# Padding slots in the expert row gather: out-of-range indices skipped by a bounds check instead of clamped, with the row buffer zeroed beforehand

A Trainium2 kernel in raw Bass, reviewed for correctness before it was run.

## The reference

~~~python
import jax, jax.numpy as jnp
from jax import lax
import numpy as np
D_MODEL = 1024
BATCH = 1
SEQ = 512
DEPTH = 1
CHUNK = 64
MEM_LEN = 256
MIX_DIM = D_MODEL
GLA_HEADS = 4
GLA_DV = MIX_DIM // 2 // GLA_HEADS
GLA_DK = GLA_DV // 2
GLA_GATE_RANK = 16
GLA_TAU = 16.0
SB_HEADS = 8
SB_HD = MIX_DIM // 2 // SB_HEADS
SB_BLOCK = 128
MEM_HEADS = 4
MEM_HD = D_MODEL // MEM_HEADS
N_EXPERTS = 32
TOP_K = 4
D_EXPERT = D_MODEL
SWIGLU_LIMIT = 7.0
SWIGLU_ALPHA = 1.702
EXPERT_BLOCK = 128
EPS = 1e-5
Q_G = GLA_HEADS * GLA_DK
V_G = GLA_HEADS * GLA_DV
SB_W = SB_HEADS * SB_HD
IN_SPLITS = (Q_G, Q_G, V_G, GLA_GATE_RANK, V_G, SB_W, SB_W, SB_W)
IN_DIM = sum(IN_SPLITS)
IN_OFFSETS = tuple(int(v) for v in np.cumsum(IN_SPLITS)[:-1])
kernel_name = "hybrid_gla_stickbreak_moe_block"
def rmsnorm(x, g):
    xf = x.astype(jnp.float32)
    y = xf * lax.rsqrt(jnp.mean(xf * xf, axis=-1, keepdims=True) + EPS)
    return (y * g.astype(jnp.float32)).astype(x.dtype)
def gla_group(q, k, v, log_a):
    B, S, H, dk = q.shape
    dv = v.shape[-1]
    nc = S // CHUNK
    qc = q.reshape(B, nc, CHUNK, H, dk)
    kc = k.astype(jnp.float32).reshape(B, nc, CHUNK, H, dk)
    vc = v.astype(jnp.float32).reshape(B, nc, CHUNK, H, dv)
    G = jnp.cumsum(log_a.astype(jnp.float32).reshape(B, nc, CHUNK, H, dk), axis=2)
    G_end = G[:, :, -1]
    k_dec = kc * jnp.exp(G_end[:, :, None] - G)
    U = jnp.einsum('bnshd,bnshv->bnhdv', k_dec, vc)
    decay = jnp.exp(G_end)
    def step(state, inp):
        d, u = inp
        state = d[..., None] * state + u
        return state, state
    init = jnp.zeros((B, H, dk, dv), jnp.float32)
    _, states = lax.scan(step, init, (jnp.moveaxis(decay, 1, 0), jnp.moveaxis(U, 1, 0)))
    states = jnp.moveaxis(states, 0, 1)
    o = jnp.einsum('bnthd,bnhdv->bnthv', qc.astype(jnp.float32), states)
    return o.reshape(B, S, H, dv).astype(q.dtype)
def stick_breaking_group(q, k, v):
    B, S, H, d = q.shape
    scale = d ** -0.5
    outs = []
    for i in range(S // SB_BLOCK):
        t0 = i * SB_BLOCK
        L = t0 + SB_BLOCK
        qb = q[:, t0:L]
        kb = k[:, :L]
        vb = v[:, :L].astype(jnp.float32)
        z = jnp.einsum('bthd,bshd->bhts', qb, kb).astype(jnp.float32) * scale
        t_pos = t0 + jnp.arange(SB_BLOCK)
        s_pos = jnp.arange(L)
        mask = s_pos[None, :] < t_pos[:, None]
        log_1mb = jnp.where(mask, jax.nn.log_sigmoid(-z), 0.0)
        suffix = lax.cumsum(log_1mb, axis=3, reverse=True) - log_1mb
        A = jnp.where(mask, jnp.exp(jax.nn.log_sigmoid(z) + suffix), 0.0)
        outs.append(jnp.einsum('bhts,bshd->bthd', A, vb))
    return jnp.concatenate(outs, axis=1).astype(q.dtype)
def memory_cross_attention(hq, m, w_mq, w_mk, w_mv, w_mo):
    B, S, _ = hq.shape
    M = m.shape[1]
    q = (hq @ w_mq).reshape(B, S, MEM_HEADS, MEM_HD)
    k = (m @ w_mk).reshape(B, M, MEM_HEADS, MEM_HD)
    v = (m @ w_mv).reshape(B, M, MEM_HEADS, MEM_HD)
    s = jnp.einsum('bthd,bmhd->bhtm', q, k).astype(jnp.float32) * (MEM_HD ** -0.5)
    p = jax.nn.softmax(s, axis=-1).astype(v.dtype)
    o = jnp.einsum('bhtm,bmhd->bthd', p, v).reshape(B, S, MEM_HEADS * MEM_HD)
    return o @ w_mo
def moe_ffn(h, w_router, b_router, w_gu, b_gu, w_down, b_down):
    B, S, D = h.shape
    N = B * S
    hf = h.reshape(N, D)
    logits = (hf @ w_router + b_router).astype(jnp.float32)
    top_vals, top_idx = lax.top_k(logits, TOP_K)
    gates = jax.nn.softmax(top_vals, axis=-1).astype(h.dtype)
    NK = N * TOP_K
    flat_e = top_idx.reshape(NK).astype(jnp.int32)
    flat_w = gates.reshape(NK)
    flat_tok = jnp.repeat(jnp.arange(N, dtype=jnp.int32), TOP_K)
    order = jnp.argsort(flat_e)
    sorted_e = flat_e[order]
    counts = jnp.bincount(flat_e, length=N_EXPERTS).astype(jnp.int32)
    padded = ((counts + EXPERT_BLOCK - 1) // EXPERT_BLOCK) * EXPERT_BLOCK
    pad_end = jnp.cumsum(padded)
    pad_start = pad_end - padded
    start = jnp.cumsum(counts) - counts
    rank = jnp.arange(NK, dtype=jnp.int32) - start[sorted_e]
    dest = pad_start[sorted_e] + rank
    n_blocks = -(-(NK + N_EXPERTS * (EXPERT_BLOCK - 1)) // EXPERT_BLOCK)
    M = n_blocks * EXPERT_BLOCK
    slot_tok = jnp.full((M,), N, jnp.int32).at[dest].set(flat_tok[order])
    slot_w = jnp.zeros((M,), h.dtype).at[dest].set(flat_w[order])
    block_start = jnp.arange(n_blocks, dtype=jnp.int32) * EXPERT_BLOCK
    block_expert = jnp.minimum(jnp.sum(block_start[:, None] >= pad_end[None, :], axis=1), N_EXPERTS - 1).astype(jnp.int32)
    h_pad = jnp.concatenate([hf, jnp.zeros((1, D), hf.dtype)], axis=0)
    xs = h_pad[slot_tok].reshape(n_blocks, EXPERT_BLOCK, D)
    def expert_block(args):
        xb, e = args
        gu = xb @ w_gu[e] + b_gu[e]
        gate, lin = gu[:, :D_EXPERT], gu[:, D_EXPERT:]
        gate = jnp.minimum(gate, SWIGLU_LIMIT)
        lin = jnp.clip(lin, -SWIGLU_LIMIT, SWIGLU_LIMIT)
        act = (lin + 1.0) * (gate * jax.nn.sigmoid(SWIGLU_ALPHA * gate))
        return act @ w_down[e] + b_down[e]
    ys = lax.map(expert_block, (xs, block_expert)).reshape(M, D) * slot_w[:, None]
    out = jax.ops.segment_sum(ys, slot_tok, num_segments=N + 1)[:N]
    return out.reshape(B, S, D)
def setup_inputs(seed: int = 0) -> dict:
    key = jax.random.key(seed)
    ks = jax.random.split(key, 24)
    def nrm(k, shape, scale):
        return jax.random.normal(k, shape, jnp.float32) * scale
    def gain(k, shape):
        return 1.0 + 0.05 * jax.random.normal(k, shape, jnp.float32)
    L = DEPTH
    return {
        'x': nrm(ks[0], (BATCH, SEQ, D_MODEL), 1.0),
        'mem': nrm(ks[1], (BATCH, MEM_LEN, D_MODEL), 1.0),
        'g_mix': gain(ks[2], (L, D_MODEL)),
        'w_in': nrm(ks[3], (L, D_MODEL, IN_DIM), D_MODEL ** -0.5),
        'w_gla_gate': nrm(ks[4], (L, GLA_GATE_RANK, Q_G), GLA_GATE_RANK ** -0.5),
        'b_gla_gate': nrm(ks[5], (L, Q_G), 0.5),
        'g_gla_head': gain(ks[6], (L, GLA_DV)),
        'w_out': nrm(ks[7], (L, MIX_DIM, D_MODEL), MIX_DIM ** -0.5),
        'g_mem_q': gain(ks[8], (L, D_MODEL)),
        'g_mem_kv': gain(ks[9], (L, D_MODEL)),
        'w_mq': nrm(ks[10], (L, D_MODEL, MEM_HEADS * MEM_HD), D_MODEL ** -0.5),
        'w_mk': nrm(ks[11], (L, D_MODEL, MEM_HEADS * MEM_HD), D_MODEL ** -0.5),
        'w_mv': nrm(ks[12], (L, D_MODEL, MEM_HEADS * MEM_HD), D_MODEL ** -0.5),
        'w_mo': nrm(ks[13], (L, MEM_HEADS * MEM_HD, D_MODEL), (MEM_HEADS * MEM_HD) ** -0.5),
        'g_ffn': gain(ks[14], (L, D_MODEL)),
        'w_router': nrm(ks[15], (L, D_MODEL, N_EXPERTS), D_MODEL ** -0.5),
        'b_router': nrm(ks[16], (L, N_EXPERTS), 0.01),
        'w_gu': nrm(ks[17], (L, N_EXPERTS, D_MODEL, 2 * D_EXPERT), D_MODEL ** -0.5),
        'b_gu': nrm(ks[18], (L, N_EXPERTS, 2 * D_EXPERT), 0.02),
        'w_down': nrm(ks[19], (L, N_EXPERTS, D_EXPERT, D_MODEL), D_EXPERT ** -0.5),
        'b_down': nrm(ks[20], (L, N_EXPERTS, D_MODEL), 0.02),
        'g_final': gain(ks[21], (D_MODEL,)),
    }
def reference(x, mem, g_mix, w_in, w_gla_gate, b_gla_gate, g_gla_head, w_out,
              g_mem_q, g_mem_kv, w_mq, w_mk, w_mv, w_mo,
              g_ffn, w_router, b_router, w_gu, b_gu, w_down, b_down, g_final):
    B, S, _ = x.shape
    for l in range(DEPTH):
        h = rmsnorm(x, g_mix[l])
        proj = h @ w_in[l]
        qg, kg, vg, glr, rg, qs, ks_, vs = jnp.split(proj, IN_OFFSETS, axis=-1)
        log_a = jax.nn.log_sigmoid((glr @ w_gla_gate[l] + b_gla_gate[l]).astype(jnp.float32)) / GLA_TAU
        o_gla = gla_group(qg.reshape(B, S, GLA_HEADS, GLA_DK) * (GLA_DK ** -0.5),
                          kg.reshape(B, S, GLA_HEADS, GLA_DK),
                          vg.reshape(B, S, GLA_HEADS, GLA_DV),
                          log_a.reshape(B, S, GLA_HEADS, GLA_DK))
        o_gla = rmsnorm(o_gla, g_gla_head[l]).reshape(B, S, V_G) * jax.nn.silu(rg)
        o_sb = stick_breaking_group(qs.reshape(B, S, SB_HEADS, SB_HD),
                                    ks_.reshape(B, S, SB_HEADS, SB_HD),
                                    vs.reshape(B, S, SB_HEADS, SB_HD)).reshape(B, S, SB_W)
        x = x + jnp.concatenate([o_gla, o_sb], axis=-1) @ w_out[l]
        x = x + memory_cross_attention(rmsnorm(x, g_mem_q[l]), rmsnorm(mem, g_mem_kv[l]),
                                       w_mq[l], w_mk[l], w_mv[l], w_mo[l])
        x = x + moe_ffn(rmsnorm(x, g_ffn[l]), w_router[l], b_router[l],
                        w_gu[l], b_gu[l], w_down[l], b_down[l])
    return rmsnorm(x, g_final)
_drawn_inputs = setup_inputs
def setup_inputs(seed=0):
    import zlib
    import numpy as np
    out = dict(_drawn_inputs(seed))
    spreads = {}
    factors = {'b_gu': 5.846, 'b_down': 6.682}
    for name, (base, spread) in spreads.items():
        noise = np.random.default_rng([zlib.crc32(name.encode()), seed]).standard_normal(out[name].shape)
        drawn = base * np.exp(spread * noise) if base else spread * noise
        out[name] = __import__('jax').numpy.asarray(drawn.astype(out[name].dtype))
    for name, factor in factors.items():
        out[name] = (out[name] * factor).astype(out[name].dtype)
    return out
~~~

## The kernel before

This version passed the check below.

Parts that the change does not touch are left out, as marked.

~~~python
from contextlib import ExitStack
import numpy as np
import concourse.bass as bass
from concourse import mybir
F32 = mybir.dt.float32
F32R = mybir.dt.float32r
I32 = mybir.dt.int32
U32 = mybir.dt.uint32
ALU = mybir.AluOpType
ACT = mybir.ActivationFunctionType
AX = mybir.AxisListType
P = 128
T = 512
TT = T // P
D = 1024
KT = D // P
M = 256
MT_ = M // P
EPS = 1e-5
GLA_CHUNK = 64
N_CHUNKS = T // GLA_CHUNK
TAU = 16.0
SB_HEADS = 8
MEM_HEADS = 4
E = 32
K = 4
C = 80
CS = 64
CX = 32
CP = CS + CX
STATIC = 2
BIG = 16
BASE_PAIRS = (E - STATIC) // 2
OVER_BLOCKS = (T - CS) // CS
MORE = 32
MAX_ITEMS = E + MORE
MAX_PAIRS = (MAX_ITEMS - STATIC) // 2
COLS = MAX_ITEMS
PADS = C
LIMIT = 7.0
ALPHA = 1.702
QG, KG, VG, GLR, RG, QS, KS, VS = 0, 256, 512, 1024, 1040, 1552, 2064, 2576
# ... lines 43 to 58 left out
PAIRS = SB_HEADS // 2
FILL = [
# ... lines 61 to 65 left out
BETWEEN = [("U", 2), ("U", 3)]
ACT_FILL = {("qg", 1), ("gs", 0), ("gs", 1), ("gend",), ("vg", 1), ("vg", 2)}
ROUTE = [
# ... lines 69 to 74 left out
ATTEND = [("pT", 0), ("pT", 1), ("oc", 0), ("pT", 2), ("pT", 3), ("oc", 1), ("oc", 2), ("oc", 3)]
FINAL = [(0, 0, D), (1, 0, D), (2, 0, D), (3, 0, 512), (3, 512, D)]
# ... lines 77 to 129 left out
SB_SEG = [(0, 0, 0), (1, 0, 512), (2, 0, 896), (2, 256, 1152)]
SB_COLS = 1280
def build(nc, x, mem, g_mix, w_in, w_gla_gate, b_gla_gate, g_gla_head, w_out, g_mem_q, g_mem_kv,
          w_mq, w_mk, w_mv, w_mo, g_ffn, w_router, b_router, w_gu, b_gu, w_down, b_down, g_final, out):
    plan = plan_banks()
    rows_dram = nc.dram_tensor("rows_scratch", [T, D], F32).ap()
    acc_dram = nc.dram_tensor("acc_scratch", [T + PADS, D], F32).ap()
    with ExitStack() as ctx:
        def sb(name, shape, dt=F32):
            return ctx.enter_context(nc.sbuf_tensor(name, shape, dt))
        def sem(name):
            return ctx.enter_context(nc.semaphore(name))
# ... lines 142 to 145 left out
        X = sb("X", [P, TT, D])
        A = sb("A", [P, 4096])
        h_at = nc.sbuf_base
        H = sb("H", [P, KT, T])
        mix_at = nc.sbuf_base
        MIX = sb("MIX", [P, KT, T])
# ... lines 152 to 158 left out
        QGb = sb("QGb", [P, 1024])
        KDb = sb("KDb", [P, 1024])
        tab_at = nc.sbuf_base
        w_glr_r = sb("w_glr_split", [P, KT, 32], F32R)
# ... lines 163 to 189 left out
        silu_t = [scratch[:, a:a + 512] for a in (7232, 5120)]
        glrT = KDb[0:33, 0:512]
        kd = KDb[:, :].rearrange("p (i c) -> p i c", i=TT)
        vg = VGb[:, :].rearrange("p (i c) -> p i c", i=TT)
        og = VGb[:, :].rearrange("p (i h d) -> p i h d", i=TT, h=4)
# ... lines 195 to 200 left out
        kmT = RGb[:, :].rearrange("p (k m) -> p k m", k=KT)
        vm = STb[:, :].rearrange("p (i d) -> p i d", i=MT_)
        qmT = A[:, :].rearrange("p (j t) -> p j t", j=8)
        probs = scratch[:, 0:4096].rearrange("p (i h m) -> p i h m", i=TT, h=MEM_HEADS)
        probsT = scratch[:, 4096:8192].rearrange("p (h m t) -> p h m t", h=MEM_HEADS, m=MT_)
        neg_max = QGb[:, 0:16]
        row_sum = QGb[:, 16:32]
        w_rt = QGb[:, 32:32 + KT * E].rearrange("p (k e) -> p k e", k=KT)
        logits = QGb[:, 320:448].rearrange("p (i e) -> p i e", i=TT)
        top_v = QGb[:, 448:480].rearrange("p (i k) -> p i k", i=TT)
        top_i = QGb[:, 480:512].rearrange("p (i k) -> p i k", i=TT)
        top_f = QGb[:, 512:528].rearrange("p (i k) -> p i k", i=TT)
        gate4 = QGb[:, 528:544].rearrange("p (i k) -> p i k", i=TT)
        pick_rank = QGb[:, 544:560]
        gsum = QGb[:, 608:612]
        tok_less = QGb[:, 612:616]
        iota_e = QGb[:, 616:648]
        iota_o = QGb[:, 648:648 + 32]
        picks = QGb[:, 680:808].rearrange("p (i e) -> p i e", i=TT)
        picks_upto = QGb[:, 808:936].rearrange("p (i e) -> p i e", i=TT)
        count = QGb[:, 936:968]
        neg_v0 = QGb[:, 968:972]
        pad_row = QGb[:, 972:973]
        neg_slot = QGb[:, 973:974]
        b_rt = QGb[:, 976:1008]
        h3T = [RGb[:, 1024 * b:1024 * b + 1024].rearrange("p (k t) -> p k t", k=KT) for b in range(2)]
        pick_rhs = STb[:, 0:16 * 3 * E].rearrange("p (n c) -> p n c", n=16)
        onehot = pick_rhs[:, :, 0:E]
        in_slot = [a[:, 384 * b:384 * b + K * C].rearrange("p (n c) -> p n c", n=K)
                   for a in (VSb, RGb) for b in range(2)]
        oh_rank = VSb[:, 768:896].rearrange("p (n e) -> p n e", n=K)
        gate_e = VSb[:, 896:1024].rearrange("p (i e) -> p i e", i=TT)
        gates_T = STb[P - E:P, 1536:2048]
        bias_rows = H[P - E:P, 6:8, :].rearrange("p a b -> p (a b)")
        no_rows = H[0:P - E, 6:8, :].rearrange("p a b -> p (a b)")
        no_gates = STb[0:P - E, 1536:2048]
        sums = [QGb[:, 320 + 48 * b:368 + 48 * b] for b in range(2)]
        over_m = VSb[:, 0:1024].rearrange("p (a b) -> p a b", a=MORE)
        over_e = QGb[:, 0:32]
        over_before = QGb[:, 32:64]
        over_upto = QGb[:, 64:96]
        item_e = QGb[:, 96:128]
        half_total = QGb[:, 128:129]
        pairs_f = QGb[:, 129:130]
        keys = [QGb[:, 130 + 32 * b:162 + 32 * b] for b in range(3)]
        by_count = QGb[:, 226:258]
        cap = QGb[:, 258:290]
        pair_less = QGb[:, 290:306]
        by_count_e = QGb[:, 416:448]
        excess = QGb[:, 680:712]
        pick_block = QGb[:, 712:728]
        pick_item = QGb[:, 728:744]
        pick_slot = QGb[:, 744:760]
        pick_has = QGb[:, 760:776]
        pick_cap = QGb[:, 776:792]
        pick_past = QGb[:, 792:808]
        oh_over = RGb[:, 1536:2048].rearrange("p (n e) -> p n e", n=16)
        over_slot = RGb[:, 0:16 * C].rearrange("p (n c) -> p n c", n=16)
        acc_f = KDb[0:C, COLS:2 * COLS]
        extra_row = KDb[0:C - CS, 2 * COLS:3 * COLS].bitcast(I32)
        src_row = KDb[0:C, 3 * COLS:4 * COLS].bitcast(I32)
        src_f = KDb[0:C, 4 * COLS:5 * COLS]
        item_expert = KDb[:, 320:320 + MAX_ITEMS].bitcast(I32)
        item_col = KDb[:, 384:384 + MAX_ITEMS].bitcast(I32)
        pairs_less_1_i = KDb[:, 448:449].bitcast(I32)
        gather_idx = KDb[0:C, 449:450].bitcast(I32)
        scatter_idx = KDb[0:C - CS, 450:451].bitcast(I32)
        col_row = [KDb[:, 600 + 4 * n:604 + 4 * n] for n in range(2)]
        gate_col, tok_col, extra_gate = [[a[:, n:n + 1] for a in col_row] for n in range(3)]
        bias_col = [KDb[:, 456 + 16 * n:472 + 16 * n] for n in range(2)]
        iota_c = KDb[:, 488:488 + C]
        bonus = KDb[:, 568:600]
        x_rows = H[0:C, 0:2, :].rearrange("p a b -> p (a b)")
        y_extra = H[0:C - CS, 2:4, :].rearrange("p a b -> p (a b)")
        g_fin = H[:, 4:6, :].rearrange("p a b -> p (a b)")
        fl = MIX[:, :, :].rearrange("p a b -> p (a b)")
        xs = [fl[:, KT * CP * n:KT * CP * (n + 1)].rearrange("p (k c) -> p k c", k=KT) for n in range(2)]
        over_rhs = fl[:, 2 * KT * CP:2 * KT * CP + 16 * 3 * MORE].rearrange("p (n c) -> p n c", n=16)
        gl_rows = [A[:, 0:1536], VGb[:, 0:1536]]
        gate_t = [A[:, 1536:2304], RGb[:, 0:768]]
        lin_t = [A[:, 2304:3072], RGb[:, 768:1536]]
        sig_t = [A[:, 3072:3840], STb[:, 0:768]]
        iota_tok = VGb[:, 1536:2048]
        no_sums = VGb[:, 0:D]
        sums_at_end = [gu_half for s in (4, 5) for gu_half in (ring[:, s, 0:D], ring[:, s, 2 * D:3 * D])]
        bias_gates = STb[:, 1536:2048]
        bias_rhs = H[:, 6:8, :].rearrange("p a b -> p (a b)")
        ring_r = nc.alloc_sbuf_tensor_at("ring_split", [P, 6, 4096], F32R, offset=ring_at)
        scratch_r = ring_r[:, 4:6, :].rearrange("p a b -> p (a b)")
        sb_hi = [scratch_r[:, 2560 * b:2560 * b + SB_COLS] for b in range(2)]
        sb_lo = [scratch_r[:, 2560 * b + SB_COLS:2560 * b + 2 * SB_COLS] for b in range(2)]
        neg_tri_r = nc.alloc_sbuf_tensor_at("neg_tri_r", [P, P], F32R, offset=tri_at)
        neg_ones_r = nc.alloc_sbuf_tensor_at("neg_ones_r", [P, P], F32R, offset=tri_at + P * 4)
        H_hi = nc.alloc_sbuf_tensor_at("H_hi", [P, KT, T], F32R, offset=h_at)
        H_lo = nc.alloc_sbuf_tensor_at("H_lo", [P, KT, T], F32R, offset=x_at)
        MIX_lo = nc.alloc_sbuf_tensor_at("MIX_lo", [P, KT, T], F32R, offset=mix_at)
        mT_hi = nc.alloc_sbuf_tensor_at("mT_hi", [P, KT, M], F32R, offset=vg_at)
        mT_lo = nc.alloc_sbuf_tensor_at("mT_lo", [P, KT, M], F32R, offset=q_at)
        tab = nc.alloc_sbuf_tensor_at("slot_table", [P, COLS, 4], F32, offset=tab_at)
        y_hi, y_lo, slot_tok = [nc.alloc_sbuf_tensor_at(name, [P, 2, 512], F32R, offset=at)
                                for name, at in (("y_hi", v_at), ("y_lo", v_at + 4096),
                                                 ("slot_tok", mix_at + 4 * 1536))]
        psum = ctx.enter_context(nc.psum_tensor("psum", [P, 8, 512], F32))
        def bank(name):
            return psum[:, plan.bank[name], :]
        s_const = sem("constants_built")
        s_x = [sem(f"x_tile_loaded_{i}") for i in range(TT)]
        s_gain = sem("gain_rows_loaded")
        s_ghead = sem("gla_gain_loaded")
        s_eps = sem("eps_built")
        s_r0 = sem("first_rstd_ready")
        s_bgu = sem("b_gu_rows_loaded")
        s_small = sem("gla_small_loaded")
        s_mem = sem("mem_rows_loaded")
        s_route_w = sem("router_weights_loaded")
        s_bd = sem("b_down_loaded")
        s_gfin = sem("g_final_loaded")
        s_qhalf = sem("first_half_of_q_chunk_loaded")
        s_w = [sem(f"ring_slot_loaded_{s}") for s in range(6)]
        s_chi = sem("chunk_hi_ready")
        s_clo = sem("chunk_lo_ready")
        s_ahi = sem("activation_hi_ready")
        s_alo = sem("mix_tile_lo_ready")
# ... lines 324 to 416 left out
        LOADS = [
# ... lines 418 to 425 left out
        X_AGAIN = 8
        LOADED = [sum(s == l[0] for l in LOADS) for s in range(6)]
        SLOT_FREED = {0: ("y2", 3, 1), 1: ("y2", 3, 1), 2: ("y2", 3, 0), 3: ("y2", 3, 0),
                      4: ("oc", 3, 1), 5: ("oc", 3, 1)}
        SPLITS = {
            "q": (0, 1, 4, None), "k": (1, 1, 5, None), "v": (2, 1, 3, None),
# ... lines 432 to 438 left out
        SPLIT_ORDER = list(SPLITS)
# ... lines 440 to 443 left out
        HI_ORDER = ([("hT", k) for k in range(KT)] + [("glr",)] + [("mix", f) for f in range(4, 8)] + [("gT", f) for f in range(4)]
                    + [("mT", k) for k in range(KT)] + [("h2T", k) for k in range(KT)]
                    + [("oc", h, dt) for h in range(MEM_HEADS) for dt in range(2)])
        def hi_count(name):
            return HI_ORDER.index(name) + 1
# ... lines 449 to 455 left out
        GU_SLOT = (4, 5, 2, 3)
# ... lines 457 to 470 left out
        def _(sp):
# ... lines 472 to 520 left out
            def item(t):
                return sp.value_load(item_expert[0:1, bass.ds(t, 1)], min_val=0, max_val=E - 1)
            def load_item_gu(t, e):
                for c in range(4):
# ... lines 525 to 548 left out
        def _(pe):
# ... lines 550 to 794 left out
            MIX_ORDER = (4, 5, 6, 0, 1, 2, 3, 7)
# ... lines 796 to 847 left out
            for stage, h in ATTEND:
# ... lines 849 to 856 left out
                else:
                    for mt in range(MT_):
                        wait_emptied(pe, ("pT", h, mt))
                    for dt in range(2):
                        b = begin(("oc", h, dt))
                        for mt in range(MT_):
                            o = h * 256 + dt * P
# ... lines 864 to 917 left out
            def route(step):
                i = step[1]
                if step[0] == "y2":
                    half = step[2]
                    def before_k(n, f):
                        wait_emptied(pe, ("oc", f // 2, f % 2))
                        if n == 4:
                            for part in step[3:]:
# ... lines 926 to 947 left out
            SET = ((3, 4, 5), (0, 1, 2))
            Y = 5
            R = (6, 7)
            LAST_BANKS = ((0, 1), (3, 4), (6, 7), (5, 2))
            LAST_Y = 2
            def x_transpose(t, b, big):
                n = C if big else CS
                per = 4 if big else KT
                for k in range(KT):
                    last = nc.tensor.transpose(psum[:, SET[b][k // per], (k % per) * n:(k % per + 1) * n],
                                               x_rows[0:n, k * P:(k + 1) * P], ident[0:n, 0:n])
                last.then_inc(s_xt, 1)
            def no_wait():
# ... lines 961 to 1144 left out
        def _(act):
# ... lines 1146 to 1208 left out
            def gate_log():
                wait_emptied(act, ("gz", 1))
                ch.link(go(KDb[:, :], log_a.rearrange("p i c -> p (i c)"), ACT.Abs))
                ch.link(go(KDb[:, :], KDb[:, :], ACT.Exp, scale=-1.0))
                go(KDb[:, :], KDb[:, :], ACT.Ln, bias=one_col[:, :]).then_inc(s_gzln, 1)
            def fill(g):
                wait_filled(act, g)
# ... lines 1216 to 1370 left out
            for stage, h in ATTEND:
# ... lines 1372 to 1377 left out
                for dt in range(2):
                    wait_filled(act, ("oc", h, dt))
                    go(H_hi[:, 2 * h + dt, :], bank(("oc", h, dt)), ACT.Copy).then_inc(s_ahi, 1)
            def rstd_3(i):
                act.wait_ge(s_res, TT + i + 1)
# ... lines 1383 to 1415 left out
            BANK = (3, 0)
# ... lines 1417 to 1460 left out
        def _(dve):
# ... lines 1462 to 1550 left out
            def fill(g):
# ... lines 1552 to 1575 left out
                elif kind == "gz":
                    j = g[1]
                    took(g, v.tensor_copy(log_a[:, 2 * j:2 * j + 2, :].rearrange("p i c -> p (i c)"), b))
                    if j == 1:
                        la = log_a.rearrange("p i c -> p (i c)")
                        dve.wait_ge(s_gzln, 1)
                        v.scalar_tensor_tensor(la, la, 0.0, KDb[:, :], ALU.min,
                                               ALU.subtract).then_inc(s_loga, 1)
                elif kind == "U":
# ... lines 1585 to 1741 left out
            for stage, h in ATTEND:
# ... lines 1743 to 1747 left out
                for dt in range(2):
                    wait_filled(dve, ("oc", h, dt))
                    took(("oc", h, dt), rest(MIX_lo[:, 2 * h + dt, :], bank(("oc", h, dt)), 1.0,
                                             H_hi[:, 2 * h + dt, :], ("oc", h, dt)))
            dve.wait_ge(s_route_w, 32)
            v.tensor_tensor(w_rt, w_rt, gcols[:, 3 * KT:4 * KT].unsqueeze(2).broadcast_to([P, KT, E]), ALU.mult)\
# ... lines 1754 to 1776 left out
                                        over_picks(top_f[:, i, :], E), ALU.is_equal))
                v.reduce_sum(picks[:, i, :], onehot[:, tile, :].rearrange("p k e -> p e k"), AX.X)\
                    .then_inc(s_picks, 1)
                dve.wait_ge(s_picks, i + 1)
                if i == 0:
                    v.tensor_copy(picks_upto[:, 0, :], picks[:, 0, :]).then_inc(s_upto, 1)
                else:
                    dve.wait_ge(s_upto, i)
                    v.tensor_tensor(picks_upto[:, i, :], picks_upto[:, i - 1, :], picks[:, i, :], ALU.add)\
                        .then_inc(s_upto, 1)
                ch.inc(v.tensor_scalar(pick_rhs[:, tile, E:2 * E], onehot[:, tile, :], tok_less[:, i:i + 1], None,
                                       ALU.mult))
            def weigh(i):
                tile = slice(K * i, K * i + K)
                dve.wait_ge(s_gexp, i + 1)
                ch.link(v.reciprocal(gsum[:, i:i + 1], gsum[:, i:i + 1]))
                ch.link(v.tensor_scalar(gate4[:, i, :], gate4[:, i, :], gsum[:, i:i + 1], None, ALU.mult))
                ch.inc(v.tensor_tensor(pick_rhs[:, tile, 2 * E:3 * E], onehot[:, tile, :],
                                       over_picks(gate4[:, i, :], E), ALU.mult))
            def sum_gates(i):
                tile = slice(K * i, K * i + K)
                ch.wait()
                v.reduce_sum(gate_e[:, i, :], pick_rhs[:, tile, 2 * E:3 * E].rearrange("p k e -> p e k"), AX.X)\
                    .then_inc(s_gatee, 1)
            def rank(i):
                tile = slice(K * i, K * i + K)
                wait_filled(dve, ("rk", i))
                ch.wait()
                took(("rk", i), v.tensor_tensor(oh_rank, onehot[:, tile, :],
                                                bank(("rk", i))[:, 0:E].unsqueeze(1).broadcast_to([P, K, E]),
                                                ALU.mult))
                dve.wait_ge(s_dve_took, n_took[0])
                ch.link(v.reduce_sum(pick_rank[:, tile], oh_rank, AX.X))
                v.tensor_tensor(in_slot[i], iota_c.unsqueeze(1).broadcast_to([P, K, C]),
                                over_picks(pick_rank[:, tile], C), ALU.is_equal).then_inc(s_onehot, 1)
            for i in range(TT):
                add_residual("y2", i, 0)
            add_residual("y2", 0, 1)
            h3_out(0)
            add_residual("y2", 1, 1)
            choose(0)
            weigh(0)
            sum_gates(0)
            rank(0)
            h3_out(1)
            add_residual("y2", 2, 1)
            choose(1)
            weigh(1)
            sum_gates(1)
            rank(1)
            h3_out(2)
            add_residual("y2", 3, 1)
            choose(2)
            rank(2)
            choose(3)
            rank(3)
            def rows_out(b, at, num):
                dst = slice(at, at + num)
                occ, row = (b[0:C, q * num:(q + 1) * num] for q in range(2))
                ch.link(v.tensor_scalar(acc_f[:, dst], occ, neg_slot[0:C, :], pad_row[0:C, :], ALU.mult, ALU.add))
                ch.link(v.tensor_tensor(acc_f[:, dst], acc_f[:, dst], row, ALU.add))
                ch.link(v.tensor_scalar_min(src_f[:, dst], acc_f[:, dst], float(T - 1)))
                ch.inc(v.tensor_copy(src_row[:, dst], src_f[:, dst]))
                return dst
            wait_filled(dve, ("table",))
            ch.wait()
            dst = rows_out(bank(("table",)), 0, E)
            ch.wait()
            dve.sem_inc(s_first, 1)
            took(("table",), v.tensor_copy(extra_row[:, dst], acc_f[CS:C, dst]))
            def tokens_out(dst):
                for h in range(2):
                    ch.inc(v.tensor_copy(tab[h * CS:h * CS + CS, dst, 1:2].rearrange("p e o -> p (e o)"), acc_f[0:CS, dst]))
            def gates_of(b, dst):
                for h in range(2):
                    ch.inc(v.tensor_copy(tab[h * CS:h * CS + CS, dst, 0:1].rearrange("p e o -> p (e o)"), b[0:CS, :]))
                return v.tensor_copy(tab[0:C - CS, dst, 2:3].rearrange("p e o -> p (e o)"), b[CS:C, :])
            tokens_out(dst)
            for i in (2, 3):
                weigh(i)
                sum_gates(i)
            wait_filled(dve, ("count",))
            took(("count",), v.tensor_copy(count, bank(("count",))[:, 0:E]))
            def gates_out():
                wait_filled(dve, ("tgate",))
                took(("tgate",), gates_of(bank(("tgate",))[:, 0:E], dst))
                wait_filled(dve, ("gatesT",))
                took(("gatesT",), v.tensor_copy(gates_T, bank(("gatesT",))[P - E:P, :]))
            def overflow():
                ch.inc(v.memset(QGb[:, 320:416], 0.0))
                ch.link(v.scalar_tensor_tensor(keys[0], count, 32.0, bonus, ALU.mult, ALU.add))
                for r in range(4):
                    key, eight = keys[(0, 1, 2, 1)[r]], slice(8 * r, 8 * r + 8)
                    ch.link(v.max(by_count[:, eight], key))
                    if r < 3:
                        ch.inc(v.scalar_tensor_tensor(keys[(1, 2, 1)[r]], key, by_count[:, 8 * r + 7:8 * r + 8], key,
                                                      ALU.is_lt, ALU.mult))
                    ch.link(v.max_index(by_count_e[:, eight].bitcast(U32), by_count[:, eight], keys[0]))
                order = by_count_e.bitcast(I32)
                body = item_expert[:, STATIC:E].rearrange("p (n u) -> p n u", u=2)
                ch.inc(v.tensor_copy(item_expert[:, 0:STATIC], order[:, 0:STATIC]))
                ch.inc(v.tensor_copy(body[:, :, 0:1], order[:, BIG:E - 1].unsqueeze(2)))
                ch.inc(v.tensor_copy(body[:, 0:BASE_PAIRS - 1, 1:2], order[:, STATIC:BIG].unsqueeze(2)))
                ch.inc(v.tensor_copy(item_expert[:, E - 1:E], order[:, E - 1:E]))
                ch.link(v.tensor_scalar(cap, keys[0], by_count[:, BIG - 1:BIG], float(C - CS), ALU.is_ge, ALU.mult))
                ch.inc(v.tensor_copy(item_col[:, 0:E], item_expert[:, 0:E]))
                ch.link(v.tensor_scalar_add(cap, cap, float(CS)))
                ch.link(v.tensor_tensor(excess, count, cap, ALU.subtract))
                ch.link(v.tensor_single_scalar(over_e, excess, 0.0, ALU.is_gt))
                for j in range(1, OVER_BLOCKS - 1):
                    ch.link(v.scalar_tensor_tensor(over_e, excess, float(CS * j), over_e, ALU.is_gt, ALU.add))
                ch.link(v.scalar_tensor_tensor(sums[0][:, 16:48], excess, float(CS * (OVER_BLOCKS - 1)), over_e,
                                               ALU.is_gt, ALU.add))
                ch.inc(v.tensor_copy(over_e, sums[0][:, 16:48]))
                for n in range(5):
                    a, o = sums[n % 2], 16 - 2 ** n
                    to = sums[(n + 1) % 2][:, 16:48] if n < 4 else over_upto
                    ch.link(v.tensor_tensor(to, a[:, 16:48], a[:, o:o + 32], ALU.add))
                ch.inc(v.tensor_tensor(over_before, over_upto, over_e, ALU.subtract))
                ch.inc(v.tensor_single_scalar(half_total, over_upto[:, E - 1:E], 0.5, ALU.mult))
                ch.link(v.tensor_tensor(over_m, over_upto.unsqueeze(1).broadcast_to([P, MORE, E]),
                                        iota_o[:, 0:MORE].unsqueeze(2).broadcast_to([P, MORE, E]), ALU.is_le))
                ch.inc(v.reduce_sum(item_e, over_m, AX.X))
                ch.link(v.tensor_scalar(pair_less, iota_o[:, 0:MORE // 2], half_total, None, ALU.is_lt))
                ch.inc(v.reduce_sum(pairs_f, pair_less, AX.X))
                ch.link(v.tensor_scalar_min(item_e, item_e, float(E - 1)))
                ch.inc(v.tensor_copy(item_expert[:, E:MAX_ITEMS], item_e))
                ch.link(v.tensor_scalar_add(pairs_f, pairs_f, float(BASE_PAIRS - 1)))
                ch.link(v.tensor_copy(pairs_less_1_i, pairs_f))
                dve.sem_inc(s_items, 1)
            def overflow_picks():
# ... lines 1908 to 1911 left out
                ch.inc(v.reduce_sum(pick_item, oh_over, AX.X))
                ch.link(v.tensor_single_scalar(pick_block, pick_past, float(CS), ALU.is_ge))
                for j in range(2, OVER_BLOCKS):
                    ch.link(v.scalar_tensor_tensor(pick_block, pick_past, float(CS * j), pick_block, ALU.is_ge,
                                                   ALU.add))
                ch.inc(v.scalar_tensor_tensor(pick_slot, pick_block, float(-CS), pick_past, ALU.mult, ALU.add))
                ch.inc(v.tensor_single_scalar(pick_has, pick_past, 0.0, ALU.is_ge))
                ch.link(v.tensor_tensor(pick_item, pick_item, pick_block, ALU.add))
# ... lines 1920 to 1936 left out
            def overflow_out():
                dve.wait_ge(s_overt, 1)
                b = psum[:, 4, :]
                dst = rows_out(b, E, MORE)
                ch.inc(v.tensor_copy(extra_row[:, dst], acc_f[CS:C, dst]))
                tokens_out(dst)
                ch.link(gates_of(b[:, 2 * MORE:3 * MORE], dst))
                dve.sem_inc(s_overdone, 1)
            STEPS = 5
# ... lines 1946 to 1955 left out
            BANK = (3, 0)
# ... lines 1957 to 1970 left out
            def expert(t):
                return dve.value_load(item_expert[0:1, bass.ds(t, 1)], min_val=0, max_val=E - 1)
            def column(t):
                return dve.value_load(item_col[0:1, bass.ds(t, 1)], min_val=0, max_val=COLS - 1)
            def columns(st, t, b, e, col):
                st.link(v.tensor_copy(bias_col[b], bguT[:, :, bass.ds(e, 1)].rearrange("p f o -> p (f o)")))
                st.link(v.tensor_copy(col_row[b], tab[:, bass.ds(col, 1), :].rearrange("p o q -> p (o q)")))
            def add_bias(b, u, to, big):
                bias = bias_col[b][:, 8 * u:8 * u + 8].rearrange("p (h b) -> p b h", h=2).unsqueeze(3)
# ... lines 1980 to 2109 left out
                    v.tensor_tensor(X[:, i, 512:D], X[:, i, 512:D], psum[:, b, :], ALU.add).then_inc(s_xfin, 1)
            def final_rows(n):
                i, a, b = FINAL[n]
                dve.wait_ge(s_fss, i + 1)
                v.scalar_tensor_tensor(xn[:, i, a:b], X[:, i, a:b], rstd[:, i:i + 1], g_fin[:, a:b], ALU.mult,
                                       ALU.mult).then_inc(s_fout, 1)
            for i in range(3):
                add_last(i)
            dve.wait_ge(s_gfin, 16)
            final_rows(0)
            add_last(3)
            for n in range(1, len(FINAL)):
                final_rows(n)
        @block.gpsimd
        def _(pool):
            ch = Chain(pool, s_pool)
            g = nc.gpsimd
            ch.link(g.memset(eps_col[:, :], EPS))
            pool.sem_inc(s_eps, 1)
            for tile, value in ((ident, 1.0), (neg_tri, -1.0), (chunk_after, 1.0 / TAU), (before, 1.0)):
                ch.inc(g.memset(tile[:, :], value))
            ch.inc(g.memset(neg_ones[:, :], -1.0))
            ch.inc(g.memset(ones[:, :], 1.0))
            ch.inc(g.memset(one_col[:, :], 1.0))
            ch.inc(g.memset(glrT, 1.0))
            ch.inc(g.memset(chunk_of[:, :], 0.0))
            ch.wait()
            def keep(tile, cmp, cm, step, base=0):
                ch.inc(g.affine_select(out=tile, in_=tile, compare_op=cmp, fill=0.0, base=base,
                                       pattern=[[step, P]], channel_multiplier=cm))
            keep(ident[:, :], ALU.is_equal, 1, -1)
            keep(neg_tri[:, :], ALU.is_ge, 1, -1)
            keep(chunk_after[:, :], ALU.is_gt, 1, -1)
            keep(before[:, :], ALU.is_gt, -1, 1)
            ch.wait()
            ch.link(g.memset(chunk_of[0:64, 0:1], 1.0 / TAU))
            ch.link(g.memset(chunk_of[64:128, 1:2], 1.0 / TAU))
            ch.link(g.memset(chunk_after[64:128, 0:64], 0.0))
            pool.sem_inc(s_const, 1)
            def mask(buf):
                for i in range(TT):
                    o = SB_SEG[i][2]
                    ins = g.affine_select(out=buf[:, o:o + P], in_=buf[:, o:o + P], compare_op=ALU.is_gt,
                                          fill=0.0, base=0, pattern=[[1, P]], channel_multiplier=-1)
                    if i < TT - 1:
                        ch.inc(ins)
                return ins
            def mask_softplus(h):
                pool.wait_ge(s_sbsp, h + 1)
                mask(sb_sp[h % 2]).then_inc(s_sbspm, 1)
            mask_softplus(0)
            mask_softplus(1)
            for p in range(PAIRS):
                for h in (2 * p, 2 * p + 1):
                    pool.wait_ge(s_sba, h + 1)
                    mask(sb_w[h % 2]).then_inc(s_sbam, 1)
                for h in (2 * p + 2, 2 * p + 3):
                    if h < SB_HEADS:
                        mask_softplus(h)
            wait_filled(pool, ("vm", 1, 1))
            g.memset(no_sums, 0.0).then_inc(s_zero, 1)
            wait_filled(pool, ("y2", 0, 0))
            ch.inc(g.memset(tab[:, :, :], 0.0))
            imp = dict(allow_small_or_imprecise_dtypes=True)
            ch.inc(g.iota(iota_e, pattern=[[1, E]], base=0, channel_multiplier=0, **imp))
            ch.inc(g.iota(iota_o, pattern=[[1, 32]], base=0, channel_multiplier=0, **imp))
            ch.inc(g.iota(iota_c, pattern=[[1, C]], base=0, channel_multiplier=0, **imp))
            ch.inc(g.iota(tok_less, pattern=[[P, TT]], base=-T, channel_multiplier=1, **imp))
            ch.inc(g.iota(pad_row, pattern=[[0, 1]], base=T, channel_multiplier=1, **imp))
            ch.inc(g.iota(bonus, pattern=[[-1, E]], base=E, channel_multiplier=0, **imp))
            ch.inc(g.iota(item_col[:, E:COLS], pattern=[[1, MORE]], base=E, channel_multiplier=0))
            ch.wait()
            ch.inc(g.memset(bonus[:, 0:1], 2.0 ** 17))
            ch.inc(g.memset(bonus[:, 1:2], 2.0 ** 16))
            ch.link(g.iota(neg_slot, pattern=[[0, 1]], base=0, channel_multiplier=-1, **imp))
            pool.sem_inc(s_const, 1)
            def first_gather(t):
                if t > 0:
                    pool.wait_ge(s_xt, t)
                g.indirect_dma_start(out=x_rows, out_offset=None, in_=rows_dram[:, :],
                                     in_offset=bass.IndirectOffsetOnAxis(src_row[:, t:t + 1], 0))\
                    .then_inc(s_xrow, 16)
            def rows_in(t, col, slots):
                pool.wait_ge(s_xt, t)
                g.tensor_copy(gather_idx[0:slots, :], src_row[0:slots, bass.ds(col, 1)]).then_inc(s_gidx, 1)
                pool.wait_ge(s_rowsout, 16 * TT)
                pool.wait_ge(s_gidx, t - 1)
                g.indirect_dma_start(out=x_rows[0:slots, :], out_offset=None, in_=rows_dram[:, :],
                                     in_offset=bass.IndirectOffsetOnAxis(gather_idx[0:slots, :], 0))\
                    .then_inc(s_xrow, 16)
            def rows_add(n, col):
                pool.wait_ge(s_yrow, n + 1)
                g.tensor_copy(scatter_idx, extra_row[:, bass.ds(col, 1)]).then_inc(s_sidx, 1)
                pool.wait_ge(s_accinit, 16 * TT)
                pool.wait_ge(s_sidx, n + 1)
                g.indirect_dma_start(out=acc_dram[:, :],
                                     out_offset=bass.IndirectOffsetOnAxis(scatter_idx, 0),
                                     in_=y_extra, in_offset=None, compute_op=ALU.add).then_inc(s_scat, 16)
            def column(t):
                return pool.value_load(item_col[0:1, bass.ds(t, 1)], min_val=0, max_val=COLS - 1)
            pool.wait_ge(s_rowsout, 16 * TT)
            pool.wait_ge(s_first, 1)
            first_gather(0)
            first_gather(1)
            pool.wait_ge(s_items, 1)
            rows_in(2, column(2), CS)
            g.iota(iota_tok, pattern=[[1, T]], base=0, channel_multiplier=0, **imp).then_inc(s_toki, 1)
            pool.wait_ge(s_overdone, 1)
            rows_in(3, column(3), C)
            rows_add(0, 0)
            rows_in(4, column(4), CS)
            rows_add(1, 1)
            pairs = pool.value_load(pairs_less_1_i[0:1, 0:1], min_val=BASE_PAIRS - 1, max_val=MAX_PAIRS - 1) + 1
            with pool.Fori(2, pairs) as i:
                rows_in(2 * i + 1, column(2 * i + 1), C)
                rows_in(2 * i + 2, column(2 * i + 2), CS)
                rows_add(i, column(2 * i - 1))
            rows_in(2 * pairs + 1, column(2 * pairs + 1), CS)
            rows_add(pairs, column(2 * pairs - 1))
            pool.wait_ge(s_scat, 16 * pairs + 16)
_INS = ["x", "mem", "g_mix", "w_in", "w_gla_gate", "b_gla_gate", "g_gla_head", "w_out", "g_mem_q",
        "g_mem_kv", "w_mq", "w_mk", "w_mv", "w_mo", "g_ffn", "w_router", "b_router", "w_gu", "b_gu",
        "w_down", "b_down", "g_final"]
def kernel(**inputs):
    import concourse.bacc as bacc
    from concourse.bass_utils import run_bass_kernel_spmd
    nc = bacc.Bacc("TRN2", target_bir_lowering=False, num_devices=1)
    arrays, args = {}, []
    for name in _INS:
        a = np.ascontiguousarray(inputs[name])
        arrays[f"in_{name}"] = a
        args.append(nc.dram_tensor(f"in_{name}", a.shape, mybir.dt.from_np(a.dtype), kind="ExternalInput").ap())
    args.append(nc.dram_tensor("out", (1, T, D), F32, kind="ExternalOutput").ap())
    build(nc, *args)
    r = run_bass_kernel_spmd(nc, [arrays], core_ids=[0])
    return r.results[0]["out"]
~~~

## The change

Padding slots of an expert block carry row numbers of T and above, which the old code clamped to T - 1 on the Vector engine before gathering. The new code copies the unclamped numbers straight into `src_row` and lets the indirect DMA drop them through `bounds_check=T - 1, oob_is_err=False`. This removes one Vector instruction from each `rows_out` call, frees the `src_f` columns and stops fetching useless rows. GpSimd zeroes `x_rows` once, early in its stream, so that slots the first gather skips hold finite data.

~~~diff
--- before.py
+++ after.py
@@ -258,9 +258,8 @@
         over_slot = RGb[:, 0:16 * C].rearrange("p (n c) -> p n c", n=16)
         acc_f = KDb[0:C, COLS:2 * COLS]
         extra_row = KDb[0:C - CS, 2 * COLS:3 * COLS].bitcast(I32)
         src_row = KDb[0:C, 3 * COLS:4 * COLS].bitcast(I32)
-        src_f = KDb[0:C, 4 * COLS:5 * COLS]
         item_expert = KDb[:, 320:320 + MAX_ITEMS].bitcast(I32)
         item_col = KDb[:, 384:384 + MAX_ITEMS].bitcast(I32)
         pairs_less_1_i = KDb[:, 448:449].bitcast(I32)
         gather_idx = KDb[0:C, 449:450].bitcast(I32)
@@ -1834,10 +1833,9 @@
                 dst = slice(at, at + num)
                 occ, row = (b[0:C, q * num:(q + 1) * num] for q in range(2))
                 ch.link(v.tensor_scalar(acc_f[:, dst], occ, neg_slot[0:C, :], pad_row[0:C, :], ALU.mult, ALU.add))
                 ch.link(v.tensor_tensor(acc_f[:, dst], acc_f[:, dst], row, ALU.add))
-                ch.link(v.tensor_scalar_min(src_f[:, dst], acc_f[:, dst], float(T - 1)))
-                ch.inc(v.tensor_copy(src_row[:, dst], src_f[:, dst]))
+                ch.inc(v.tensor_copy(src_row[:, dst], acc_f[:, dst]))
                 return dst
             wait_filled(dve, ("table",))
             ch.wait()
             dst = rows_out(bank(("table",)), 0, E)
@@ -2167,8 +2165,10 @@
                     if h < SB_HEADS:
                         mask_softplus(h)
             wait_filled(pool, ("vm", 1, 1))
             g.memset(no_sums, 0.0).then_inc(s_zero, 1)
+            wait_filled(pool, ("oc", 0, 0))
+            ch.link(g.memset(x_rows, 0.0))
             wait_filled(pool, ("y2", 0, 0))
             ch.inc(g.memset(tab[:, :, :], 0.0))
             imp = dict(allow_small_or_imprecise_dtypes=True)
             ch.inc(g.iota(iota_e, pattern=[[1, E]], base=0, channel_multiplier=0, **imp))
@@ -2186,17 +2186,19 @@
             def first_gather(t):
                 if t > 0:
                     pool.wait_ge(s_xt, t)
                 g.indirect_dma_start(out=x_rows, out_offset=None, in_=rows_dram[:, :],
-                                     in_offset=bass.IndirectOffsetOnAxis(src_row[:, t:t + 1], 0))\
+                                     in_offset=bass.IndirectOffsetOnAxis(src_row[:, t:t + 1], 0),
+                                     bounds_check=T - 1, oob_is_err=False)\
                     .then_inc(s_xrow, 16)
             def rows_in(t, col, slots):
                 pool.wait_ge(s_xt, t)
                 g.tensor_copy(gather_idx[0:slots, :], src_row[0:slots, bass.ds(col, 1)]).then_inc(s_gidx, 1)
                 pool.wait_ge(s_rowsout, 16 * TT)
                 pool.wait_ge(s_gidx, t - 1)
                 g.indirect_dma_start(out=x_rows[0:slots, :], out_offset=None, in_=rows_dram[:, :],
-                                     in_offset=bass.IndirectOffsetOnAxis(gather_idx[0:slots, :], 0))\
+                                     in_offset=bass.IndirectOffsetOnAxis(gather_idx[0:slots, :], 0),
+                                     bounds_check=T - 1, oob_is_err=False)\
                     .then_inc(s_xrow, 16)
             def rows_add(n, col):
                 pool.wait_ge(s_yrow, n + 1)
                 g.tensor_copy(scatter_idx, extra_row[:, bass.ds(col, 1)]).then_inc(s_sidx, 1)
~~~

## The check

The check is the build for the chip, then a run in the instruction-level simulator with its race detector on. The run must end, and the outputs must be finite and agree with the reference within bounds. The ways it can end:

A. it passes
B. a data race: two accesses to the same memory (SBUF, PSUM or DRAM) that nothing orders, a PSUM bank conflict among them
C. a semaphore race: a wait that different increments can meet, or an increment or clear that is not ordered with a wait and can change what the wait sees
D. deadlock or hang: instructions wait on each other for ever, whether the build finds the cycle, the simulator stops, or the run times out
E. NaN or inf turns up in an output or on the way
F. wrong values: finite, but they differ from the reference by more than the check allows
G. a read of memory that was never written or still holds another tile's data, or an access out of bounds
H. the build refuses the kernel: no space, an operand or instruction that the hardware rules do not allow, or a check of the builder such as low-precision accumulation
I. the chip stops the program with an error

## The review, before the run

**Indices.** `acc_f` is `occ * neg_slot + pad_row + row`. An empty slot c gives T + c, at most 512 + 79 = 591. A filled slot gives a token below 512, because `tok_less` starts at -T. The bound of T - 1 = 511 therefore keeps every real token and drops every pad. The scatter still uses `extra_row`, which addresses `acc_dram` with T + PADS = 592 rows, so 591 stays inside. Safe.

**Int conversion.** `v.tensor_copy(src_row[:, dst], acc_f[:, dst])` reads after a `ch.link`, as the old clamp did. The next readers of `acc_f` only read it. `src_f` has no other user in the code shown. Safe.

**Skipped rows.** A skipped slot keeps whatever `x_rows` held, such as zeros or an earlier expert's row. Both are finite. A pad's gate is zero and its `acc` row is a pad row, so stale rows do not reach the output. `rows_in(…, CS)` writes only 64 partitions, and `x_transpose` reads `n = C if big else CS`, which matches.

**Semaphore counts.** Each gather still adds 16 to `s_xrow`. The new memset goes through `ch.link` on the Pool chain, so the chain does its own counting. `s_zero` is raised before the new wait, so the stores that need it are not delayed.

**Deadlock.** ("oc", 0, 0) is filled before ("y2", 0, 0), which Pool already awaited. PE needs nothing from Pool in between in the code shown. Safe.

**The new memset of `x_rows`.** This place deserves the least trust. `x_rows = H[0:C, 0:2, :]` covers partitions 0–79 of feature tiles 0 and 1. `H_hi` is allocated at `offset=h_at`, the base taken just before `H`, so `H_hi[:, 0:2, :]` is the same memory.

`H` is not idle after the memory queries are formed. In the ATTEND loop ScalarE runs `wait_filled(act, ("oc", h, dt))` and then `go(H_hi[:, 2 * h + dt, :], bank(("oc", h, dt)), ACT.Copy)`. For h = 0 that writes `H_hi[:, 0, :]` and then `H_hi[:, 1, :]`. VectorE reads the same tiles in `rest(MIX_lo[:, 2 * h + dt, :], …, H_hi[:, 2 * h + dt, :], …)`. HI_ORDER lists the eight "oc" tiles as high halves, and the y2 step waits for each ("oc", f // 2, f % 2), so the output projection reads them for all four token tiles.

Pool waits for `wait_filled(pool, ("oc", 0, 0))` and then runs `g.memset(x_rows, 0.0)`. That wait orders the memset after PE's earlier reads of the old h2T contents. It does not order it against ScalarE, which wakes on the same fill of the same bank. Nothing makes Pool wait for `s_ahi`, and nothing makes ScalarE wait for Pool.

The memset covers 1024 fp32 per partition, and the ScalarE copy of tile 0 covers 512. At 1.2 GHz and about one element per cycle that is roughly 850 ns against at least 430 ns, both released by one event. They overlap in time as well as lacking an ordering. The copy to tile 1, VectorE's remainder read and the first y2 matmuls are also unordered with the memset.

The later `wait_filled(pool, ("y2", 0, 0))` comes after the memset and cannot help. Even there the other token tiles' y2 matmuls would still read `H_hi[:, 0:2, :]`. A safe point would follow the last y2 group, such as after `s_rowsout`, where the first gather already waits.

If the detector missed the conflict, zeros could replace 80 of 128 features in up to two tiles of head 0's attended output, giving finite wrong values.

**Build.** The memset is plain fp32 on GpSimd in SBUF. The bounds arguments belong to an indirect DMA on the Pool queue, which is the queue that supports it. No objection is expected.

Chances: A 2%, B 91%, C 1%, D 1%, E 0.5%, F 3%, G 0.5%, H 0.7%, I 0.3%.

Forecast: B

## The result

The version read memory that it had not written, or went out of bounds.

~~~text
RuntimeError: Attempt to read data for sbuf tensor H_hi_52 (id: 36) accessed memory that's potentially conflicting with
  - H (line 139, 
~~~

## The repair

A later version passed the same check. Against the failing version:

~~~diff
--- before.py
+++ after.py
@@ -2160,20 +2160,18 @@
             for p in range(PAIRS):
                 for h in (2 * p, 2 * p + 1):
                     pool.wait_ge(s_sba, h + 1)
                     mask(sb_w[h % 2]).then_inc(s_sbam, 1)
                 for h in (2 * p + 2, 2 * p + 3):
                     if h < SB_HEADS:
                         mask_softplus(h)
             wait_filled(pool, ("vm", 1, 1))
             g.memset(no_sums, 0.0).then_inc(s_zero, 1)
-            wait_filled(pool, ("oc", 0, 0))
-            ch.link(g.memset(x_rows, 0.0))
             wait_filled(pool, ("y2", 0, 0))
             ch.inc(g.memset(tab[:, :, :], 0.0))
             imp = dict(allow_small_or_imprecise_dtypes=True)
             ch.inc(g.iota(iota_e, pattern=[[1, E]], base=0, channel_multiplier=0, **imp))
             ch.inc(g.iota(iota_o, pattern=[[1, 32]], base=0, channel_multiplier=0, **imp))
             ch.inc(g.iota(iota_c, pattern=[[1, C]], base=0, channel_multiplier=0, **imp))
             ch.inc(g.iota(tok_less, pattern=[[P, TT]], base=-T, channel_multiplier=1, **imp))
             ch.inc(g.iota(pad_row, pattern=[[0, 1]], base=T, channel_multiplier=1, **imp))
             ch.inc(g.iota(bonus, pattern=[[-1, E]], base=E, channel_multiplier=0, **imp))
@@ -2203,18 +2201,20 @@
                 pool.wait_ge(s_yrow, n + 1)
                 g.tensor_copy(scatter_idx, extra_row[:, bass.ds(col, 1)]).then_inc(s_sidx, 1)
                 pool.wait_ge(s_accinit, 16 * TT)
                 pool.wait_ge(s_sidx, n + 1)
                 g.indirect_dma_start(out=acc_dram[:, :],
                                      out_offset=bass.IndirectOffsetOnAxis(scatter_idx, 0),
                                      in_=y_extra, in_offset=None, compute_op=ALU.add).then_inc(s_scat, 16)
             def column(t):
                 return pool.value_load(item_col[0:1, bass.ds(t, 1)], min_val=0, max_val=COLS - 1)
+            wait_filled(pool, ("y2", 3, 1))
+            ch.link(g.memset(x_rows, 0.0))
             pool.wait_ge(s_rowsout, 16 * TT)
             pool.wait_ge(s_first, 1)
             first_gather(0)
             first_gather(1)
             pool.wait_ge(s_items, 1)
             rows_in(2, column(2), CS)
             g.iota(iota_tok, pattern=[[1, T]], base=0, channel_multiplier=0, **imp).then_inc(s_toki, 1)
             pool.wait_ge(s_overdone, 1)
             rows_in(3, column(3), C)
~~~

## Which parts matter

Each of these was run through the same check:

- only the part of the repair at lines 2169 to 2170 (from `wait_filled(pool, ("oc", 0, 0))`) of the failing version: passed the check
- only the part of the repair at lines 2212 to 2212 (from `pool.wait_ge(s_rowsout, 16 * TT)`) of the failing version: read memory that it had not written, or went out of bounds, as before

## Why

**The fault.** Two added lines cause it:

`wait_filled(pool, ("oc", 0, 0))`
`ch.link(g.memset(x_rows, 0.0))`

`x_rows = H[0:C, 0:2, :]` is a view of `H`: partitions 0–79, feature tiles 0 and 1, 2 × 512 = 1024 fp32 per partition. `H_hi` is a separate tensor placed on the same bytes by `alloc_sbuf_tensor_at(..., offset=h_at)`. `H_hi[:, 0, :]` and `H_hi[:, 1, :]` hold the high halves of ("oc", 0, 0) and ("oc", 0, 1).

Those two tiles come into use from the moment the memset is released:

1. PE fills ("oc", 0, 0). That one event releases ScalarE, which copies into `H_hi[:, 0, :]`, and GpSimd, which zeroes tiles 0 and 1 through `H`.
2. ("oc", 0, 1) is filled later, and ScalarE copies it into `H_hi[:, 1, :]`.
3. VectorE reads each of these tiles through `H_hi` in `rest(MIX_lo[:, 2 * h + dt, :], ...)`.
4. The y2 step waits until the "oc" banks are emptied. HI_ORDER lists the "oc" tiles as high halves, so PE's y2 work uses them for all four token tiles.

No line shown orders the memset with steps 2 to 4, or with ScalarE's copy in step 1. When the memset lands on a tile after ScalarE's copy, the last write to those bytes came through `H`. The next read through `H_hi` then finds bytes that belong to `H`, which is what the message says: `Attempt to read data for sbuf tensor H_hi_52 (id: 36) accessed memory that's potentially conflicting with` `H (line 139,`. Line 139 is the `nc.sbuf_tensor` call inside `sb`. It names where `H` was allocated, not the write.

**Which lines of the repair matter.** Removing the early wait and memset is enough: that part alone passed. Adding the late wait and memset while keeping the early pair failed as before. The early memset is therefore the whole cause, and removing it is a cure: the attended output is no longer overwritten.

The late pair, `wait_filled(pool, ("y2", 3, 1))` and `ch.link(g.memset(x_rows, 0.0))`, is not needed for this check. It restores the purpose of the change, finite rows in slots the first gather skips, at a point where it does no harm. ("y2", 3, 1) is the last y2 group in the order in which VectorE consumes them. If PE fills them in that order, which lies in lines left out, ScalarE's copies, VectorE's reads and PE's reads of those tiles lie behind it by then.

The bounds check and the removal of `src_f` stay in the passing version, so they have no part in the fault.

**What is not settled.** The message is cut off before it names the reading instruction. The reader may be VectorE's `rest` or a y2 matmul, on tile 0 or tile 1. Why the ownership check objected and the race detector did not is not shown. Nor is it shown why the first gathers' skipped slots raised no complaint in the run without any memset.

## On a chip

The hazard is there too. The Trainium skill's architecture page says that the engines run in parallel and that unsynchronised access to the same memory is a real hazard, and the code puts no wait between the memset and the use of `H_hi`. Zeros landing after ScalarE's copy would replace the high halves of up to 80 of 128 features in the two tiles of head 0, which can give finite wrong values; whether they land that late depends on timing, and no chip run is shown.

## The review in hindsight

The review found the cause and chose another letter: it forecast B and the result was G. The deciding step was right: `x_rows` lies on `H_hi[:, 0:2, :]`, and the wait on ("oc", 0, 0) releases the memset while those tiles are being written and still have to be read.

The flaw lies in what it drew from "`H_hi[:, 0:2, :]` is the same memory". It treated the overlap only as two unordered accesses to one address. `H` and `H_hi` are two allocations over the same bytes, and the last writer here could be the `H` view while the readers of the attended output used `H_hi`. That is a read of bytes holding another tensor's data, with or without a race report. The review listed those readers itself, VectorE's remainder and the y2 matmuls, yet gave G 0.5%. Its fallback, "If the detector missed the conflict", went straight to wrong values and passed over an ownership check.

Its proposed safe point, after `s_rowsout`, was not run. The repair waits on ("y2", 3, 1) instead.

## What to carry to other kernels

When an initialising write moves into a buffer that shares bytes with other tensors, list every view that overlaps those bytes and find the last access, read or write, to the old contents through each. Check that the new write is ordered after all of them, not merely after the first event at which the old contents look dead. When the overlapping views are separate allocations, a misplaced write can surface in the simulator as a read of another tensor's data before it surfaces as a race. After a repair, run its parts alone: here the removal cured the fault, and the new placement was not what made the check pass.
